# A change to a kernel

A Trainium2 kernel in raw Bass. Each change is traced through the code before it is run; then its result is given, and at the end why.

## The inputs

From the reference program:

~~~python
D_MODEL = 2048
BATCH = 1
SEQ = 256
DEPTH = 1
HEAD_DIM = 128
N_HEADS = D_MODEL // HEAD_DIM
N_FOX_HEADS = N_HEADS // 2
N_NSA_HEADS = N_HEADS - N_FOX_HEADS
NSA_GROUP = 4
NSA_KV_HEADS = N_NSA_HEADS // NSA_GROUP
D_MIX = (N_FOX_HEADS + N_NSA_HEADS) * HEAD_DIM
CMP_BLOCK = 32
CMP_STRIDE = 16
SLC_BLOCK = 64
SLC_TOPK = 16
WINDOW = 512
Q_BLOCK = 128
D_FF = -(-8 * D_MODEL // (3 * 256)) * 256
RMS_EPS = 1e-6
NEG_INF = -1e30
FORCE_SCORE = 1e9
FOX_W = N_FOX_HEADS * HEAD_DIM
NSA_W = N_NSA_HEADS * HEAD_DIM
KV_W = NSA_KV_HEADS * HEAD_DIM
IN_SPLITS = (FOX_W, FOX_W, FOX_W, N_FOX_HEADS, NSA_W, KV_W, KV_W, KV_W, KV_W, KV_W, KV_W, 3 * N_NSA_HEADS)
IN_WIDTH = sum(IN_SPLITS)
N_ATTN_HEADS = 8
ATTN_WIDTH = N_ATTN_HEADS * HEAD_DIM
N_CONV_GROUPS = 8
CONV_CH = N_CONV_GROUPS * HEAD_DIM
MIX_WIDTH = ATTN_WIDTH + CONV_CH
IN_COLS = 3 * ATTN_WIDTH + 2 * CONV_CH
CONV_K = 31
MOBA_BLOCK = 256
MOBA_TOPK = 3
Q_CHUNK = 128
N_MOD = 6
LN_EPS = 1e-5
NEG_INF_2 = -1e30
def setup_inputs(seed=0):
    out = dict(first_inputs(seed))
    for name, value in second_inputs(seed + 1).items():
        if name != "x":
            out[name + "_2"] = value
    return out
def setup_inputs(seed=0):
    import zlib
    import numpy as np
    out = dict(_drawn_inputs(seed))
    spreads = {}
    factors = {'attn_norm': 4.545,
     'fox_q_norm': 8.0,
     'fox_k_norm': 8.0,
     'nsa_q_norm': 8.0,
     'cmp_k_norm': 8.0,
     'slc_k_norm': 8.0,
     'win_k_norm': 8.0,
     'cmp_pos_k': 28.553,
     'cmp_pos_v': 7.786,
     'ffn_norm': 3.858,
     'mix_pre_g_2': 8.0,
     'mix_post_g_2': 181.127,
     'conv_b_2': 57.04,
     'conv_ln_g_2': 171.843,
     'conv_ln_b_2': 179.377,
     'ffn_pre_g_2': 182.105,
     'ffn_post_g_2': 200.0}
    for name, (base, spread) in spreads.items():
        noise = np.random.default_rng([zlib.crc32(name.encode()), seed]).standard_normal(out[name].shape)
        drawn = base * np.exp(spread * noise) if base else spread * noise
        out[name] = __import__('jax').numpy.asarray(drawn.astype(out[name].dtype))
    for name, factor in factors.items():
        out[name] = (out[name] * factor).astype(out[name].dtype)
    return out
~~~

## The kernel

This version passes the check below. Parts that the changes do not touch are left out, as marked.

~~~python
def build_two_blocks(nc, io, out):
    import concourse.bass as bass
    from concourse import mybir
    from contextlib import ExitStack
    import itertools
    F32, F32R = mybir.dt.float32, mybir.dt.float32r
    ACT = mybir.ActivationFunctionType
    ALU = mybir.AluOpType
    AX = mybir.AxisListType
    P = 128
    T, D = io["x"].shape[1], io["x"].shape[2]
    TT = T // P
    KD = D // P
# ... lines 14 to 18 left out
    CW = 512
# ... lines 20 to 26 left out
    CONV_K, CONV_CH = io["conv_w_2"].shape[1], io["conv_w_2"].shape[2]
    CONV_G = CONV_CH // P
# ... lines 29 to 32 left out
    W = {n: wview(n) for n in ("w_in", "w_out", "w_gate", "w_up", "w_down",
                               "w_in_2", "w_out_2", "w_gate_2", "w_up_2", "w_down_2", "ada_w_2")}
# ... lines 35 to 37 left out
    pending = []
    def chunk(w, n0, st, prev=None, k0=0, nu=NU, n_step=0, ada=None, **more):
        c = dict(w=w, n0=n0, n_step=n_step, st=st, prev=prev, k0=k0, nu=nu, C=pos["C"], U=pos["U"],
                 R=pos["R"], ada=None, keep=pending.pop() if pending else None, **more)
        if ada is not None and ada["half"] == 1:
            pending.append(dict(kind=ada["kind"], dst=ada["dst"], row=ada["row"]))
# ... lines 44 to 63 left out
    for i, (n0, cons) in enumerate(IN1):
        S_IN1.append(chunk("w_in", n0, "act", prev))
        prev = cons
        if i in CMP_BEHIND:
            CMP.append(dict(w=("cmp_w_k", "cmp_w_v")[len(CMP)], kind=len(CMP), U=pos["U"], R=pos["R"], C=None, nu=4,
                            prev=None, ada=None, keep=None))
# ... lines 70 to 73 left out
    assert IN1[SMALL_OUT - 1][1][0] == "value"
# ... lines 75 to 79 left out
    ada_blk, n_row, n_col = [0], [0], [0]
    def ada_pair(kind, col, dst, step=0, n=1):
        b = ada_blk[0]
        ada_blk[0] += n
        count = n_col if kind == "col" else n_row
        i = count[0]
        count[0] += n
        return [dict(kind=kind, col=col, dst=dst, blk=b, row=i, half=h, step=step) for h in range(2)]
    def out_pairs(w, dst, prev, ada, first):
        got = []
        for p in range(2):
            a = ada[p] or [None, None]
            for h in range(2):
                n = 2 * p + h
                got.append(chunk(w, n * CW, "mid", prev, ada=a[h], first=first if n == 0 else None))
                if w == "w_out" and n == 0:
                    pos["R"] -= HELD
                prev = ("add", dst, n, *(("sum", 1) if dst == "x" else ("gated_copy", 3)))
        return got, prev
    HELD = 4
    S_OUT1, prev = out_pairs("w_out", "x", None,
                             [ada_pair("row", 4 * CW * 2, 0), ada_pair("row", 4 * CW * 2 + CW, CW)], "mix1")
    LAST_OUT1 = prev
    def ffn(tag, dst, ada_list, f, prev=None):
        steps, pair0 = [], f * (FF // CW)
        groups = [4, 4, 3]
        assert sum(groups) * CW == FF
        done = 0
        al = list(ada_list)
        for g, n in enumerate(groups):
            def pair(j, trips, prev):
                a = [None, None]
                if al and al[0] is None:
                    al.pop(0)
                elif al:
                    blocks = [al.pop(0) for _ in range(min(trips, len(al)))]
                    assert len(blocks) == trips
                    st = blocks[1][1] - blocks[0][1] if trips > 1 else 0
                    assert all(blocks[q + 1][1] - blocks[q][1] == st and blocks[q + 1][0] == blocks[q][0]
                               for q in range(trips - 1))
                    a = ada_pair(blocks[0][0], blocks[0][1], blocks[0][2], st, trips)
                col = (done + j) * CW
                q = pair0 + done + j
                a1 = chunk("w_gate" + tag, col, "act", prev, n_step=CW, ada=a[0])
                a2 = chunk("w_up" + tag, col, "act", ("gate", q), n_step=CW, ada=a[1])
                if trips > 1:
                    for k, m in (("C", 2), ("U", 2 * NU), ("R", 2 * NU)):
                        pos[k] += m * (trips - 1)
                    if a[0]:
                        pos["A"] += 8 * (trips - 1)
                        pending[0]["row"] += trips - 1
                        pending[0]["dst"] += (trips - 1) * (4 if a[0]["kind"] == "col" else CW)
                    else:
                        assert a1["keep"] is None
                return [a1, a2], ("up", q, 4 * j)
            body, nxt = pair(0, 1, prev)
            steps += body
            j = 1
            while j < n:
                trips = 1
                while j + trips < n and (not al or pending and (len(al) > trips and al[trips][0] == al[0][0]
                                         and al[trips][1] - al[trips - 1][1] == CW)):
                    trips += 1
                if trips > 1:
                    body, _ = pair(j, trips, nxt)
                    steps.append(dict(loop=trips, body=body))
                else:
                    body, _ = pair(j, 1, nxt)
                    steps += body
                j += trips
                nxt = ("up", pair0 + done + j - 1, 4 * (j - 1))
            prev = nxt
            kc = 4 * n
            for p in range(2):
                a = [None, None]
                if al:
                    k_, c_, d_ = al.pop(0)
                    a = ada_pair(k_, c_, d_)
                for h in range(2):
                    m = 2 * p + h
                    steps.append(chunk("w_down" + tag, m * CW, "mid", prev, k0=4 * done, nu=kc // KPU, ada=a[h],
                                       pairs=pair0 + done + n, first="ffn" if m == 0 else None))
                    how = ("copy" if dst == "y" and g == 0 else "part", None)
                    if g == len(groups) - 1:
                        how = ("sum", 2) if dst == "x" else ("gated_sum", 5)
                    prev = ("add", dst, m, *how)
            done += n
# ... lines 167 to 176 stand in the diff
           (0, ("plain", "mq", 0)), (CW, ("plain", "mq", 4)), (2 * CW, ("plain", "mk", 0)),
           (3 * CW, ("plain", "mk", 4)), (4 * CW, ("value", "mv", 0)), (5 * CW, ("value", "mv", 4))]
    S_IN2 = []
    prev = None
    CONV_POOL = [1, 2, 3, 7]
    CONV_DVE = [g for g in range(CONV_G) if g not in CONV_POOL]
    CONV_A, CONV_B = 3, 5
    early = [(k, g) for k in range(CONV_K) for g in CONV_DVE if g < 4]
    late = [(k, g) for k in range(CONV_K) for g in CONV_DVE if g >= 4]
    PRODUCTS = ([(k, g) for k in range(1, CONV_K) for g in CONV_POOL if g < 4]
                + [(k, g) for k in range(1, CONV_K) for g in CONV_POOL if g >= 4])
    N_TMP = 8
    N_POOL_CONV = len(CONV_POOL) + len(PRODUCTS)
    PRODUCTS_EARLY = 2 * NU * (CONV_B - CONV_A)
    for i, (n0, cons) in enumerate(IN2):
        cv = []
        if CONV_A <= i < CONV_B:
            per = -(-len(early) // (CONV_B - CONV_A))
            cv = early[(i - CONV_A) * per:(i - CONV_A + 1) * per]
        if i >= CONV_B:
            per = -(-len(late) // (len(IN2) - CONV_B))
            cv = late[(i - CONV_B) * per:(i - CONV_B + 1) * per]
        prods = []
        if CONV_A <= i < CONV_B:
            per = PRODUCTS_EARLY // (CONV_B - CONV_A)
            prods = range((i - CONV_A) * per, (i - CONV_A + 1) * per)
        if i >= CONV_B:
            per = -(-(len(PRODUCTS) - PRODUCTS_EARLY) // (len(IN2) - CONV_B))
            prods = range(PRODUCTS_EARLY + (i - CONV_B) * per,
                          min(PRODUCTS_EARLY + (i - CONV_B + 1) * per, len(PRODUCTS)))
# ... lines 207 to 221 stand in the diff
    LAST_C = {"in1": C_IN1, "out1": S_OUT1[-1]["C"] + 1, "ffn1": S_FFN1[-1]["C"] + 1,
              "in2": S_IN2[-1]["C"] + 1, "out2": S_OUT2[-1]["C"] + 1, "ffn2": S_FFN2[-1]["C"] + 1}
    LAST_U = {"ffn1": S_FFN1[-1]["U"] + S_FFN1[-1]["nu"], "ffn2": S_FFN2[-1]["U"] + S_FFN2[-1]["nu"], "in1": U_IN1, "out2": S_OUT2[-1]["U"] + NU, "in2": S_IN2[-1]["U"] + NU}
    TAIL = S_FFN2[-1]
    assert TAIL["ada"] is None and TAIL["first"] is None
    BY_TILE = {S_FFN1[-1]["C"]: 1, S_OUT2[-1]["C"]: 2, TAIL["C"]: 3}
    HEADS = {S_IN1[0]["C"]: 0, S_IN2[0]["C"]: 2 * NU, S_FFN2[0]["C"]: 3 * NU}
    EARLY_HEAD = 3
    SQUARES = [(0, 0, q) for q in range(D // CW)]
    SQUARES += [(i, t, q) for i in (1, 2) for q in range(D // CW) for t in range(TT)]
    SQUARES += [(i, t, q) for q in range(D // CW) for i in (3, 4) for t in range(TT)]
    SQUARES += [(5, t, q) for q in range(D // CW) for t in range(TT)]
    SQ_AT = {key: n + 1 for n, key in enumerate(SQUARES)}
    TURNS = [c for _, c in IN1 if c[0] != "value"] + [c for _, c in IN2 if c[0] not in ("value", "keep_a")]
    NORMED = [c for _, c in IN1 if c[0] in ("normed", "kv")]
    consumer_of = {}
    def note(steps, last):
        for s in steps:
            for trip in range(s.get("loop", 1)):
                for c in s.get("body", [s]):
                    p = c["prev"]
                    C = c["C"] + 2 * trip
                    if p:
                        consumer_of[C - 1] = (p[0], p[1] + trip) if p[0] in ("gate", "up") else p
        consumer_of[C] = last
    note(S_IN1, LAST1)
    note(S_OUT1, LAST_OUT1)
    note(S_FFN1, LAST_FFN1)
    note(S_IN2, LAST2)
    note(S_OUT2, LAST_OUT2)
    note(S_FFN2, LAST_FFN2)
    READ, n_free = {}, [0, 0]
    for C in range(len(consumer_of)):
        p = consumer_of[C]
        if p[0] in ("gate", "up", "glu"):
# ... lines 257 to 273 left out
    with top:
# ... lines 275 to 283 left out
        x_res = sb("x_res", [P, TT, D])
# ... lines 285 to 287 left out
        conv_rows = sb("conv_rows", [CONV_K, CONV_CH], F32, begin)
# ... lines 289 to 316 left out
        conv_w_cols = sb("conv_w_cols", [P, CONV_G, CONV_K + 1])
# ... lines 318 to 322 left out
        sq_sum = sb("sq_sum", [P, 6, TT, D // CW])
# ... lines 324 to 330 left out
        x_dot_y = sb("x_dot_y", [P, TT, D // CW])
        filler("fill_small", 416 - 4 * TT * (D // CW))
# ... lines 333 to 386 left out
        gate_row1 = sb("gate_row1", [P, D], F32, B)
# ... lines 388 to 394 left out
        a_keep = sb("a_keep", [P, TT, CW], F32, Cs)
        uT = sb("uT", [P, CONV_G, CONV_K - 1 + T], F32, Cs)
# ... lines 397 to 409 left out
        y_acc = sb("y_acc", [P, TT, D], F32, Ds)
        gate_row2 = sb("gate_row2", [P, D], F32, Ds)
        ada_row = sb("ada_row", [P, CW], F32, Ds)
# ... lines 413 to 425 left out
        X_CUTS = [0, 256] + list(range(CW, D + 1, CW))
# ... lines 427 to 446 left out
        ada_bias_loaded, ada_used, ada_summed, ada_out = (sem("ada_bias_loaded"), sem("ada_used"),
                                                          sem("ada_summed"), sem("ada_out"))
# ... lines 449 to 465 left out
        uT_zero, conv_prod, conv_pool, conv_dve = sem("uT_zero"), sem("conv_prod"), sem("conv_pool"), sem("conv_dve")
# ... lines 467 to 500 left out
        def keep(eng, prev, t, put, done):
# ... lines 502 to 506 left out
            if kind == "glu":
                o = uT[:, 4 * prev[1]:4 * prev[1] + 4, CONV_K - 1 + t * P:CONV_K - 1 + (t + 1) * P]
# ... lines 509 to 527 left out
        def is_held(c, u):
            return c is S_OUT1[0] and u >= NU - HELD
# ... lines 530 to 540 left out
        def _(sp):
# ... lines 542 to 556 left out
            def slot_free(R, r, stride):
# ... lines 558 to 560 left out
                sp.wait_ge(lo_done, at((R if R < S_OUT1[0]["R"] + NU - HELD else R + HELD) + 1, r, stride))
            def ada_load(c, r, i):
# ... lines 563 to 566 left out
                if c is S_OUT2[0] and i == 0:
                    sp.wait_ge(conv_pool, N_POOL_CONV)
                k = a["half"] * 8 + 2 * i
                n0 = at(a["col"], r, a["step"])
                sp.dma_start(ada_raw[:, unit % 2], W["ada_w_2"][:, k:k + KPU, bass.ds(n0, CW)]).then_inc(
                    ada_loaded[unit % 2], 16)
                if a["half"] == 0 and i == 0:
# ... lines 574 to 576 left out
            def load(c, r):
                for u in range(c["nu"]):
# ... lines 579 to 588 left out
                    ada_at = ADA_LATE if c is S_OUT2[0] else ADA_FIRST if c is S_FFN1[0] else ADA_AT
# ... lines 590 to 601 left out
            c0 = S_OUT1[0]
# ... lines 603 to 611 left out
            def load_out1(c, r):
# ... lines 613 to 616 left out
                elif c is S_OUT1[1]:
# ... lines 618 to 632 left out
            run(S_OUT1, sp, load_out1)
            run(S_FFN1, sp, load)
            run(S_IN2, sp, load)
            run(S_OUT2, sp, load)
# ... lines 637 to 639 left out
            run(S_FFN2, sp, load)
            for h in range(2):
                sp.wait_ge(x_out, h + 1)
                sp.dma_start(out[0, 0:P, h * D // 2:(h + 1) * D // 2],
                             x_res[:, 0, h * D // 2:(h + 1) * D // 2]).then_inc(out_stored, 16)
            for n, (c0, c1) in enumerate(((0, 1024), (1024, 1536), (1536, D))):
# ... lines 646 to 649 left out
        def _(pool):
# ... lines 651 to 674 left out
            link(pool.iota(cmp_tab[:, :, :, :], pattern=pat, base=base, channel_multiplier=1,
                           allow_small_or_imprecise_dtypes=True))
            for h in range(NSA_H):
                slope = 2.0 ** (-8.0 * (h + 1) / NSA_H)
                link(pool.tensor_scalar(cmp_tab[:, :, h, :], cmp_tab[:, :, h, :], slope, None, ALU.mult))
            link(pool.affine_select(out=cmp_tab[:, :, :, :], in_=cmp_tab[:, :, :, :], pattern=pat,
                                    compare_op=ALU.is_ge, fill=BIG, base=base, channel_multiplier=1))
            link(pool.memset(cmp_ok[:, :, :], 1.0))
            link(pool.affine_select(out=cmp_ok[:, :, :], in_=cmp_ok[:, :, :], pattern=[pat[0], pat[2]],
                                    compare_op=ALU.is_ge, fill=0.0, base=base, channel_multiplier=1))
            pool.memset(ada_bias[:, :], 0.0).then_inc(tables_made, 1)
            pool.wait_ge(small_mm, 1)
            pool.memset(spread[:, :, :, :, :], 0.0).then_inc(spread_zero, 1)
            pool.wait_ge(cum_copied, 1)
            pool.wait_ge(cols_turned, 1)
            pool.wait_ge(ws_split, 1)
            for h in range(FOX_H):
                r0 = 32 * (h % 4)
                link(pool.partition_broadcast(tabs[:, h, :], cumT[r0:r0 + 1, h // 4, :]))
            for h in range(FOX_H):
                link(pool.tensor_tensor(near[:, h, :], mask[:, P:T], tabs[:, h, 0:P], ALU.subtract))
                pool.tensor_tensor(tabs[:, h, :], mask[:, :], tabs[:, h, :], ALU.subtract).then_inc(decay_made, 1)
                pool.wait_ge(decay_made, h + 1)
            pool.wait_ge(o_lo, N_OUT_1)
            link(pool.memset(mask2[:, :], 0.0))
            link(pool.affine_select(out=mask2[:, :], in_=mask2[:, :], pattern=[[-1, T]], compare_op=ALU.is_ge,
                                    fill=BIG, base=P, channel_multiplier=1))
            link(pool.memset(quads[:, :], 0.0))
            for a in range(4):
                ins = pool.affine_select(out=quads[:, :], in_=quads[:, :], pattern=[[0, 4], [-1, 32]],
                                         compare_op=ALU.not_equal, fill=1.0, base=-32 * a, channel_multiplier=1)
                if a < 3:
                    link(ins)
            ins.then_inc(quads_made, 1)
            def sum_row(i):
                pool.wait_ge(ada_used, 2 * ROW_AT[i])
# ... lines 711 to 719 stand in the diff
            for half in range(2):
                pool.wait_ge(turn_out_a, TURNS.index(("glu", half)) + 1)
                pool.wait_ge(turn_out_d, TURNS.index(("glu", half)) + 1)
                for g in [g for g in CONV_POOL if g // 4 == half]:
                    pool.tensor_scalar(convT[:, g, :], uT[:, g, 0:T], conv_w_cols[:, g, 0:1], cols[:, 86 + g:87 + g],
                                       ALU.mult, ALU.add).then_inc(conv_pool, 1)
                    done += 1
                    pool_at[g] = done
                for n, (k, g) in enumerate(PRODUCTS):
                    if g // 4 == half:
                        pool.wait_ge(conv_prod, n + 1)
                        pool.wait_ge(conv_pool, pool_at[g])
                        pool.tensor_tensor(convT[:, g, :], convT[:, g, :], conv_tmp[:, n % N_TMP, :],
                                           ALU.add).then_inc(conv_pool, 1)
                        done += 1
                        pool_at[g] = done
            pool.wait_ge(ln_mu, 1)
            for half in range(2):
                part = convT[:, half * CONV_G // 2:(half + 1) * CONV_G // 2, :]
                pool.tensor_tensor(part, part, conv_mu.unsqueeze(1).to_broadcast([P, CONV_G // 2, T]),
                                   ALU.subtract).then_inc(ln_sub, 1)
            pool.wait_ge(ln_sq, 2)
            for n, g in enumerate((CONV_G // 2, CONV_G // 4, CONV_G // 8)):
# ... lines 743 to 749 stand in the diff
            pe.wait_ge(ident_made, 5)
            pe.wait_ge(gain_loaded, 16)
            pe.transpose(MISC[0][:, 0:KD], rows0[0:KD, :], ident[0:KD, 0:KD]).then_inc(gain_turned, 1)
            def turn_params():
                pe.wait_ge(gain_ready, 1)
                pe.wait_ge(params_loaded, 16 * N_PARAM)
                pe.transpose(MISC[0][:, 0:110], rows0[0:110, :], ident[0:110, 0:110])
                pe.transpose(MISC[0][:, 128:192], rows1[:, :], ident[0:64, 0:64])
                for g in range(CONV_G):
                    ins = pe.transpose(MISC[1][:, 32 * g:32 * g + CONV_K], conv_rows[:, g * P:(g + 1) * P],
                                       ident[0:CONV_K, 0:CONV_K])
                ins.then_inc(cols_turned, 1)
            def turn_x(i):
                j = i % NU
                if i < NU:
                    pe.wait_ge(x_loaded[j if j < 2 else j // 2 + 1], 32)
                else:
                    wait_read(pe, S_OUT1[j // 2]["C"])
                if i >= 2:
                    pe.wait_ge(act_hi_done, i - 1)
                    pe.wait_ge(act_lo_done, i - 1)
                for c in range(KPU):
                    k = KPU * j + c
                    for t in range(TT):
                        ins = pe.transpose(TURN[i % 2][:, (c * TT + t) * P:(c * TT + t + 1) * P],
                                           x_res[:, t, k * P:(k + 1) * P], ident[:, :])
                ins.then_inc(xn_turned, 1)
            def keep_busy(n):
                for _ in range(n):
                    pe.matmul(TURN[1][:, 0:P], ident[:, :], ident[:, :], start=True, stop=True)
            def early_gemm(c):
                turn_x(0)
                turn_x(1)
                def after(u):
                    if u + 2 < NU:
# ... lines 785 to 799 left out
            def out1_gemm(c, r):
                if c is S_OUT1[3]:
# ... lines 802 to 818 left out
            def first_gemm(c, n):
                if n == 2:
                    wait_read(pe, S_FFN1[-1]["C"])
# ... lines 822 to 925 left out
            def gemm(c, r, before=lambda u: None, after=lambda u: None, units=None):
                C, nu = c["C"], c["nu"]
                by_tile = {TAIL["C"]: SPLIT_SLOTS}.get(C, 1) if C in BY_TILE else 0
                for u in units or range(nu):
                    if u == 0:
                        if c is S_OUT1[0] or c is S_OUT2[0]:
                            pe.wait_ge(reduced, 2 * (N_JOB1 if c is S_OUT1[0] else len(JOBS)))
# ... lines 933 to 936 left out
                    if c.get("first") == "mix2" and u < NU - CONV_G // KPU:
                        pe.wait_ge(o_lo, N_OUT_1 + KPU * (u + 1))
                    if c.get("first") == "mix2" and u >= NU - CONV_G // KPU:
                        pe.wait_ge(ln_lo, 1 if u < NU - CONV_G // KPU // 2 else 2)
                    if c.get("first") == "ffn":
# ... lines 942 to 956 left out
                    if u == 2 and (c is MOD_AT or c is S_IN2[1]):
                        half = 0 if c is MOD_AT else 1
# ... lines 959 to 961 left out
                        pe.wait_ge(ada_cols, (half + 1) * N_MOD)
                        pe.matmul(MISC[0][:, 0:w_cols], quads[:, :], col_part[:, half * w_cols:(half + 1) * w_cols],
# ... lines 964 to 1064 left out
            def compressed(i):
# ... lines 1066 to 1074 left out
                if i in (N_JOB1, N_JOB1 + 1):
                    gemm(S_OUT1[0], None, units=[i - N_JOB1])
# ... lines 1077 to 1083 left out
            gemm(S_OUT1[0], None, units=range(2, NU))
            run(S_OUT1[1:], pe, out1_gemm)
            gemm(S_FFN1[0], None, lambda u: pe.wait_ge(act_lo_done, NU + u + 1),
                 lambda u: turn_x(NU + u + 4) if u in (2, 3) else None)
            run(S_FFN1[1:], pe, gemm)
            first_gemm(S_IN2[0], 2)
            run(S_IN2[1:-1], pe, gemm)
# ... lines 1091 to 1096 left out
            def layer_norm(i):
# ... lines 1098 to 1100 left out
                if i in (len(JOBS), len(JOBS) + 1):
                    gemm(S_OUT2[0], None, units=[i - len(JOBS)])
            gemm(S_IN2[-1], None, after=mean_sum)
            attend(N_JOB1, len(JOBS), probT2, layer_norm)
            gemm(S_OUT2[0], None, units=range(2, NU))
            run(S_OUT2[1:], pe, gemm)
            first_gemm(S_FFN2[0], 3)
            run(S_FFN2[1:], pe, gemm)
        @block.scalar
        def _(act):
# ... lines 1111 to 1120 left out
            def root(i):
                act.wait_ge(ms_ready, i + 1)
                act.activation(std[:, i, :], mean_sq[:, i, :], ACT.Sqrt, bias=consts[:, 0:1],
                               scale=1.0 / D).then_inc(std_ready, 1)
# ... lines 1125 to 1205 left out
                                       scale=1.0 / HD).then_inc(kc_std, 1)
                split(c, r, before, after=after)
            def out1_split(c, r):
                split(c, r, after=lambda u: tile_hi(NU + u - 4) if c is S_OUT1[3] and u >= 4 else None)
            def ffn1_split(c):
                def after(u):
                    if u < 2:
                        tile_hi(NU + u + 4)
                    if u >= 6:
                        tile_hi(NU + u)
                    if u == 5:
                        root(1)
                        act.wait_ge(rstd_ready, 2)
                split(c, None, after=after)
            def pre(prev, C, r):
                if prev is None:
                    return
                A_, free = acc(C - 1), acc_free[(C - 1) % 2]
                kind = prev[0]
                if kind == "gate":
                    q = prev[1]
                    if q >= 1:
                        act.wait_ge(h_ready, at(2 * q, r, 2))
                    for t in range(TT):
                        g = rstd[:, 1, t:t + 1] if q < FF // CW else 1.0
                        act.activation(ysb[:, t, :], A_[t][:, :], ACT.Silu, scale=g).then_inc(sig_ready, 1)
                elif kind == "add" and prev[3] == "gated_copy":
                    for t in range(TT):
                        square(prev[4], t, prev[2], A_[t][:, :])
                elif kind == "value":
                    for t in range(TT):
                        ins = act.activation(vals[prev[1]][:, t, prev[2]:prev[2] + HPC, :].rearrange("p h d -> p (h d)"),
                                             A_[t][:, :], ACT.Copy, scale=rstd[:, 0, t:t + 1] if prev[1] == "fv" else 1.0)
                        if t == TT - 1:
                            ins.then_inc(free, 1)
# ... lines 1241 to 1246 stand in the diff
                            ins.then_inc(free, 1)
                elif kind == "glu":
                    for t in range(TT):
                        act.activation(zsb[:, t, :], A_[t][:, :], ACT.Sigmoid).then_inc(glu_sig, 1)
                elif kind == "plain":
                    i = TURNS.index(prev)
                    if i >= 1:
                        act.wait_ge(turned, i)
                    for t in range(TT):
                        ins = act.activation(ysb[:, t, :], A_[t][:, :], ACT.Copy,
                                             scale=rstd[:, 0, t:t + 1] if prev[1] == "kcvc" else 1.0)
                        if t == TT - 1:
                            ins.then_inc(free, 1)
                elif kind in ("normed", "kv"):
                    k = HPC if kind == "normed" else NSA_G
                    m = NORMED.index(prev)
                    for t in range(TT):
                        if kind == "kv":
                            act.activation(vals["vs" if prev[1] == "ks" else "vw"][:, t, :, :].rearrange(
                                "p h d -> p (h d)"), A_[t][:, NSA_G * HD:], ACT.Copy, scale=rstd[:, 0, t:t + 1])
                        for h in range(k):
                            link(act.activation(zsb[:, t, h * HD:(h + 1) * HD], A_[t][:, h * HD:(h + 1) * HD],
                                                ACT.Square, scale=rstd[:, 0, t:t + 1],
                                                accum_out=head_ss[:, t * HPC + h:t * HPC + h + 1]))
                    if m >= 1:
                        act.wait_ge(head_sq, m)
                    act.activation(head_std[:, :], head_ss[:, :], ACT.Sqrt, bias=consts[:, 0:1],
                                   scale=1.0 / HD).then_inc(head_std_ready, 1)
            def finished_squares(prev, C):
                if prev is None or prev[0] != "add" or prev[4] is None or prev[3] == "gated_copy":
                    return
                _, dst, n, _, i = prev
                wait_read(act, C - 1)
                for t in range(TT):
                    d = x_res if dst == "x" else y_acc
                    square(i, t, n, d[:, t, n * CW:(n + 1) * CW])
            def post(prev, C, r):
# ... lines 1284 to 1296 left out
                keep(act, prev, 0, lambda o, s, g: act.activation(o, s, ACT.Copy, scale=g), turn_out_a)
            def product(n):
# ... lines 1299 to 1304 left out
                act.activation(conv_tmp[:, n % N_TMP, :], uT[:, g, k:k + T], ACT.Copy,
                               scale=conv_w_cols[:, g, k:k + 1]).then_inc(conv_prod, 1)
            def split(c, r, before=lambda u: None, units=None, after=lambda u: None):
                prods = list(c.get("products", []))
                for u in units or range(c["nu"]):
# ... lines 1310 to 1320 left out
                    for _ in range(-(-len(prods) // (c["nu"] - u))):
                        product(prods.pop(0))
                    if u == 3:
                        pre(c["prev"], c["C"], r)
                    if u == (3 if c is S_FFN1[0] else 5):
                        finished_squares(c["prev"], c["C"])
                    if u == 5 and c in S_OUT2[1:]:
# ... lines 1328 to 1372 left out
            def compressed(i):
# ... lines 1374 to 1380 left out
                early_split(S_OUT1[0], i, N_JOB1)
            attend(0, N_JOB1, probT1, row_min1, row_sum1, compressed)
            split(S_OUT1[0], None, units=range(EARLY, NU))
            run(S_OUT1[1:], act, out1_split)
            ffn1_split(S_FFN1[0])
            run(S_FFN1[1:], act, split)
            root_table()
            split(S_IN2[0], None, units=range(EARLY_HEAD))
            for t in range(TT):
                last_square(LAST_FFN1, LAST_C["ffn1"], t)
            root(2)
            first_split(S_IN2[0], 2)
            run(S_IN2[1:], act, split)
            def layer_norm(i):
# ... lines 1395 to 1397 left out
                if i in (N_JOB1 + 2, N_JOB1 + 3):
                    half = i - N_JOB1 - 2
                    part = slice(half * CONV_G // 2, (half + 1) * CONV_G // 2)
                    act.wait_ge(ln_sub, half + 1)
# ... lines 1402 to 1406 left out
                early_split(S_OUT2[0], i, len(JOBS))
                if i == len(JOBS) + 1:
                    conv_hi(0)
            def conv_hi(half):
                g0, g1 = half * CONV_G // 2, (half + 1) * CONV_G // 2
                act.wait_ge(ln_y, half + 1)
# ... lines 1413 to 1419 left out
            split(S_OUT2[0], None, units=[EARLY])
            conv_hi(1)
            split(S_OUT2[0], None, units=range(EARLY + 1, NU))
            run(S_OUT2[1:], act, split)
            root_table()
            split(S_FFN2[0], None, units=range(EARLY_HEAD))
            for t in range(TT):
                last_square(LAST_OUT2, LAST_C["out2"], t)
            root(3)
            for t in range(TT):
# ... lines 1430 to 1433 left out
                square(4, t, 3, y_acc[:, t, D - CW:D])
            root(4)
            first_split(S_FFN2[0], 3)
            run(S_FFN2[1:], act, split)
            root_table()
            for t in range(TT):
                last_square(LAST_FFN2, LAST_C["ffn2"], t)
                act.wait_ge(ms_end, t + 1)
                act.activation(std[:, 5, t:t + 1], mean_sq[:, 5, t:t + 1], ACT.Sqrt, bias=consts[:, 0:1],
                               scale=1.0 / D).then_inc(std_end, 1)
        @block.vector
        def _(dve):
# ... lines 1446 to 1455 left out
            def mean_root(i):
                dve.wait_ge(ss_act, SQ_AT[i, 0 if i == 0 else TT - 1, D // CW - 1])
# ... lines 1458 to 1461 left out
            def first_split(c, n):
# ... lines 1463 to 1509 left out
                if n == 3:
                    dve.wait_ge(x_new, 2 * D // CW)
# ... lines 1512 to 1547 left out
            def in1_split(c, r):
# ... lines 1549 to 1551 left out
                def after(u):
# ... lines 1553 to 1562 left out
                    if c is S_IN1[1] and u == 6:
# ... lines 1564 to 1566 left out
                        dve.tensor_copy(conv_w_cols[:, :, 0:CONV_K],
                                        MISC[1][:, 0:32 * CONV_G].rearrange("p (g k) -> p g k", k=32)[
                                            :, :, 0:CONV_K]).then_inc(cols_ready, 1)
# ... lines 1570 to 1621 left out
            def out1_split(c, r):
                split(c, r, after=lambda u: tile_lo(NU + u - 4) if c is S_OUT1[3] and u >= 4 else None)
# ... lines 1624 to 1700 left out
            def post(prev, C, r):
# ... lines 1702 to 1714 left out
                keep(dve, prev, 1, lambda o, s, g: dve.tensor_scalar(o, s, g, None, ALU.mult), turn_out_d)
            conv_n, conv_at = [0], {}
            def conv_step(k, g):
# ... lines 1718 to 1723 left out
                src, wk = uT[:, g, k:k + T], conv_w_cols[:, g, k:k + 1]
# ... lines 1725 to 1728 left out
                else:
                    o = part if k < CONV_K - 1 else convT[:, g, :]
# ... lines 1731 to 1733 left out
            def ada_step(c, r, i):
# ... lines 1735 to 1737 left out
                for kk in range(KPU):
                    k = a["half"] * 8 + 2 * i + kk
                    w = ada_raw[:, unit % 2, kk, :]
                    cc = c_act[:, k:k + 1]
                    if k == 0:
                        if a["kind"] == "col":
                            dve.wait_ge(ada_summed, 2)
                        elif a["row"] >= 1:
                            dve.wait_ge(ada_summed, at(a["row"], r, 1))
# ... lines 1747 to 1752 left out
                if a["kind"] == "col" and a["half"] == 1 and i == 3:
                    dve.wait_ge(ada_used, at(2 * unit + 2, r, 16))
                    dve.transpose(ada_t[:, :], ada_acc[:, :]).then_inc(ada_turned, 1)
                    dve.wait_ge(ada_turned, at(a["row"] + 1, r, 1))
                    w_cols = CW // 32
                    dve.tensor_reduce(col_part[:, bass.ds(at(w_cols * a["row"], r, w_cols), w_cols)],
                                      ada_t[:, :].rearrange("p (b i) -> p b i", i=32), AX.X, ALU.add).then_inc(
                        ada_cols, 1)
            def ada_keep(a, r):
                if a["kind"] == "col":
                    return
                dve.wait_ge(ada_summed, at(a["row"] + 1, r, 1))
                row = gate_row1 if a["kind"] == "row" else gate_row2
                o = row[:, bass.ds(at(a["dst"], r, CW), CW)]
                dve.tensor_tensor(o, ada_row[:, :], o, ALU.mult).then_inc(ada_out, 1)
            def mods(half):
                n = 2 * KD
                dve.wait_ge(mods_summed, half + 1)
                for q in range(4):
                    ins = dve.tensor_copy(mod_cols[32 * q:32 * q + 32, half * n:(half + 1) * n],
                                          MISC[0][32 * q:32 * q + 32, 0:4 * n].rearrange("p (n q) -> p n q", q=4)[:, :, q])
                link(ins)
                sh, sc = half * n, half * n + KD
                dve.tensor_copy(norm_shift[:, 2 + half, :], mod_cols[:, sh:sh + KD])
                link(dve.scalar_tensor_tensor(norm_scale[:, 2 + half, :], mod_cols[:, sc:sc + KD], 1.0,
                                              cols[:, (2 + half) * KD:(3 + half) * KD], ALU.add, ALU.mult))
            def split(c, r, before=lambda u: None, after=lambda u: None, units=None):
                nu = c["nu"]
                conv = list(c.get("conv", []))
                for u in units or range(nu):
# ... lines 1783 to 1792 left out
                    for _ in range(-(-len(conv) // (nu - u))):
                        conv_step(*conv.pop(0))
                    ada_at = ADA_AT
                    if c is S_OUT1[0] or c is S_OUT2[0]:
                        ada_at = ADA_LATE
                    if c is S_FFN1[0]:
# ... lines 1799 to 1801 left out
                    if u == 2 and c is S_OUT1[2]:
                        dve.wait_ge(gate_loaded, 16)
                    if u == 7 and (c is MOD_AT or c is S_IN2[1]):
                        mods(0 if c is MOD_AT else 1)
                    if u == 2 and c["keep"]:
                        ada_keep(c["keep"], r)
# ... lines 1808 to 1917 left out
            for w in (1, 2, 4, 8, 16):
                link(dve.tensor_scalar(along[:, w:2 * w], along[:, 0:w], float(w), None, ALU.add))
            link(dve.transpose(across, along))
            dve.wait_ge(ident_made, 1)
            for q in range(4):
                quad = slice(32 * q, 32 * q + 32)
                dve.tensor_tensor(ident[quad, quad], along[quad, :], across[quad, :], ALU.is_equal).then_inc(ident_made, 1)
            dve.wait_ge(ident_made, 5)
            dve.wait_ge(gain_turned, 1)
            dve.tensor_copy(norm_scale[:, 0, :], MISC[0][:, 0:KD]).then_inc(gain_ready, 1)
            dve.wait_ge(gain_ready, 1)
            run_in1(dve, in1_split, lambda c: split(c, None))
            dve.wait_ge(gates_ready, 1)
            dve.wait_ge(cmp_exp, 1)
            probs4 = cmp_prob[:, :, :].rearrange("p (t h) n -> p t h n", t=TT)
            link(dve.tensor_tensor(probs4, probs4, cmp_ok[:, :, :].unsqueeze(2).to_broadcast([P, TT, NSA_H, 32]),
                                   ALU.mult))
            link(dve.tensor_reduce(cmp_sum[:, :], cmp_prob[:, :, :], AX.X, ALU.add))
            link(dve.tensor_scalar(cmp_sum[:, :], cmp_sum[:, :], 1e-30, None, ALU.max))
            link(dve.reciprocal(cmp_min[:, :], cmp_sum[:, :]))
            link(dve.tensor_tensor(cmp_min[:, :].rearrange("p (t h) -> p t h", t=TT),
                                   cmp_min[:, :].rearrange("p (t h) -> p t h", t=TT),
                                   gates[:, :, :].rearrange("p t (h b) -> p t h b", b=3)[:, :, :, 0], ALU.mult))
            dve.tensor_tensor(cmp_prob[:, :, :], cmp_prob[:, :, :],
                              cmp_min[:, :].unsqueeze(2).to_broadcast([P, TT * NSA_H, 32]), ALU.mult).then_inc(cmp_p, 1)
            def compressed(i):
                early_split(S_OUT1[0], i, N_JOB1)
            attend(0, N_JOB1, row_min1, row_sum1, row_inv1, compressed)
            dve.wait_ge(c_ready, 1)
            split(S_OUT1[0], None, units=range(EARLY, NU))
            run(S_OUT1[1:], dve, out1_split)
            ffn1_split(S_FFN1[0])
            run(S_FFN1[1:], dve, split)
            split(S_IN2[0], None, units=range(2))
            for t in range(TT):
                last_add(LAST_FFN1, LAST_C["ffn1"], t)
# ... lines 1954 to 1959 stand in the diff
                    dve.wait_ge(ln_std, 1)
                    dve.reciprocal(conv_rs[:, :], conv_rs[:, :]).then_inc(ln_d, 1)
                early_split(S_OUT2[0], i, len(JOBS))
                if i == len(JOBS) + 1:
                    dve.wait_ge(ln_d, 1)
                    for half in range(2):
                        part = convT[:, half * CONV_G // 2:(half + 1) * CONV_G // 2, :]
                        dve.tensor_tensor(part, part, conv_rs[:, :].unsqueeze(1).to_broadcast([P, CONV_G // 2, T]),
                                          ALU.mult).then_inc(ln_y, 1)
            def conv_lo(half):
                k0, k1 = half * CONV_G // 2, (half + 1) * CONV_G // 2
                dve.wait_ge(ln_hi, half + 1)
                dve.tensor_tensor(mid_lo[:, CONV_G + k0:CONV_G + k1, :], convT[:, k0:k1, :],
                                  mid_hi[:, CONV_G + k0:CONV_G + k1, :].bitcast(F32), ALU.subtract).then_inc(
                    ln_lo, 1)
            dve.wait_ge(conv_pool, N_POOL_CONV)
            dve.wait_ge(conv_dve, len(early) + len(late))
            dve.tensor_reduce(conv_part, convT[:, :, :].rearrange("p g t -> p t g"), AX.X, ALU.add).then_inc(ln_part, 1)
            dve.wait_ge(ln_sum, 1)
            dve.tensor_scalar(conv_mu, MISC[0][:, 0:T], 1.0 / CONV_CH, None, ALU.mult).then_inc(ln_mu, 1)
            attend(N_JOB1, len(JOBS), row_min2, row_sum2, row_inv2, layer_norm)
            conv_lo(0)
            split(S_OUT2[0], None, units=[EARLY])
            conv_lo(1)
# ... lines 1984 to 1991 stand in the diff
            dve.wait_ge(ss_act, SQ_AT[3, 1, 3])
            dve.tensor_reduce(mean_sq[:, 3, :], sq_sum[:, 3, :, :], AX.X, ALU.add).then_inc(ms_ready, 1)
            last_add(LAST_OUT2, LAST_C["out2"], 1)
            dve.wait_ge(std_ready, 4)
            dve.reciprocal(rstd[:, 3, :], std[:, 3, :]).then_inc(rstd_ready, 1)
            dot(1, 3)
            dve.wait_ge(rstd_ready, 4)
            r3, dots, r3_sq, both, own, total = (rstd[:, 3, :], head_ss[:, 0:2], head_ss[:, 2:4], head_ss[:, 4:6],
                                                 head_rstd[:, 0:2], head_rstd[:, 2:4])
            link(dve.tensor_reduce(dots, x_dot_y[:, :, :], AX.X, ALU.add))
            link(dve.tensor_tensor(dots, dots, r3, ALU.mult))
            link(dve.scalar_tensor_tensor(both, dots, 2.0, mean_sq[:, 2, :], ALU.mult, ALU.add))
            link(dve.tensor_tensor(r3_sq, r3, r3, ALU.mult))
            dve.wait_ge(ss_act, SQ_AT[4, 1, 3])
            link(dve.tensor_reduce(own, sq_sum[:, 4, :, :], AX.X, ALU.add))
            link(dve.tensor_tensor(total, own, r3_sq, ALU.mult))
            link(dve.tensor_tensor(total, total, both, ALU.add))
            dve.tensor_scalar(mean_sq[:, 4, :], total, 0.0, None, ALU.max).then_inc(ms_ready, 1)
            gated_add(0)
            dve.wait_ge(std_ready, 5)
            dve.reciprocal(rstd[:, 4, :], std[:, 4, :]).then_inc(rstd_ready, 1)
            dve.wait_ge(rstd_ready, 5)
            dve.wait_ge(gate_loaded, 32)
            first_split(S_FFN2[0], 3)
            run(S_FFN2[1:], dve, split)
            q3 = slice(D - CW, D)
            for t in range(TT):
                last_add(LAST_FFN2, LAST_C["ffn2"], t)
                dve.wait_ge(ss_act, SQ_AT[5, t, 3])
                dve.tensor_tensor(y_acc[:, t, q3], y_acc[:, t, q3], gate_row2[:, q3], ALU.mult).then_inc(y_gated, 1)
                dve.tensor_reduce(mean_sq[:, 5, t:t + 1], sq_sum[:, 5, t, :], AX.X, ALU.add).then_inc(ms_end, 1)
                dve.wait_ge(std_end, t + 1)
                dve.reciprocal(rstd[:, 5, t:t + 1], std[:, 5, t:t + 1]).then_inc(rstd_end, 1)
                dve.wait_ge(rstd_end, t + 1)
                dve.wait_ge(y_gated, TT * (D // CW) - 1 + t)
                if t == 0:
                    gated_out(0, 0, 1024)
                    gated_out(0, 1024, D)
                else:
                    gated_out(1, 0, 1024)
                    gated_out(1, 1024, 1536)
                    gated_out(1, 1536, D)
INPUTS = ["x", "attn_norm", "w_in", "fox_forget_bias", "fox_q_norm", "fox_k_norm", "nsa_q_norm", "cmp_k_norm",
          "slc_k_norm", "win_k_norm", "cmp_pos_k", "cmp_pos_v", "cmp_w_k", "cmp_w_v", "w_out", "ffn_norm",
          "w_gate", "w_up", "w_down", "c_2", "ada_w_2", "ada_b_2", "mix_pre_g_2", "mix_post_g_2", "w_in_2",
          "conv_w_2", "conv_b_2", "conv_ln_g_2", "conv_ln_b_2", "w_out_2", "ffn_pre_g_2", "ffn_post_g_2",
          "w_gate_2", "w_up_2", "w_down_2"]
def kernel(**inputs):
# ... lines 2040 to 2045 left out
    for name in INPUTS:
        a = np.ascontiguousarray(inputs[name])
        arrays[f"in_{name}"] = a
        io[name] = nc.dram_tensor(f"in_{name}", a.shape, mybir.dt.from_np(a.dtype), kind="ExternalInput").ap()
# ... lines 2050 to 2054 left out
~~~

## The check

Each version is built for the chip and then run in the instruction-level simulator with its race detector on. The run must end, and the outputs must be finite and agree with the reference within bounds. A version can fail by a data race, a semaphore race, a deadlock, NaN or inf, wrong values, a read of memory that it has not written, or a refusal by the build. The simulator fills memory that was never written with NaN and refuses most reads of bytes that still belong to an earlier tile.

## Change 1, to the kernel above

~~~diff
--- before.py
+++ after.py
@@ -167,10 +167,11 @@
         return steps, prev
     col_blocks = [("col", part * D + q * CW, (i * 4 + q) * 4) for i, part in enumerate((0, 1, 3, 4))
                   for q in range(4)]
-    S_FFN1, LAST_FFN1 = ffn("", "x", col_blocks, 0, LAST_OUT1)
+    S_FFN1, LAST_FFN1 = ffn("", "x", col_blocks + [("row", 2 * D + 2 * CW, 2 * CW)], 0, LAST_OUT1)
+    KEEP_FFN1 = pending.pop()
     assert not pending
     N_MOD = n_col[0] // 2
-    assert n_row[0] == 2
+    assert n_row[0] == 3
     MOD_AT = next(c for c in S_FFN1 if "loop" not in c and c["ada"] and c["ada"]["row"] >= N_MOD)
     IN2 = [(3 * 1024, ("keep_a", 0)), (4 * 1024, ("glu", 0)), (3 * 1024 + CW, ("keep_a", 1)),
            (4 * 1024 + CW, ("glu", 1)),
@@ -207,15 +208,16 @@
         S_IN2.append(chunk("w_in_2", n0, "act", prev, conv=cv, products=prods))
         prev = cons
     LAST2 = prev
-    S_OUT2, LAST_OUT2 = out_pairs("w_out_2", "y", None, [ada_pair("row", 2 * D + q * CW, q * CW) for q in (2, 3)], "mix2")
-    KEEP_OUT2 = pending.pop()
+    S_OUT2, LAST_OUT2 = out_pairs("w_out_2", "y", None, [ada_pair("row", 2 * D + 3 * CW, 3 * CW), None], "mix2")
+    assert not pending
+    N_ROW1 = n_row[0]
     S_FFN2, LAST_FFN2 = ffn("_2", "y", [None] + [("row2", 5 * D + q * CW, q * CW) for q in range(4)], 1)
     ROW_AT = {}
-    for s_ in S_OUT1 + S_OUT2 + S_FFN2:
+    for s_ in S_OUT1 + S_FFN1 + S_OUT2 + S_FFN2:
         for trip in range(s_.get("loop", 1)):
             for c_ in s_.get("body", [s_]):
                 a_ = c_["ada"]
-                if a_ and a_["half"] == 1:
+                if a_ and a_["half"] == 1 and a_["kind"] != "col":
                     ROW_AT[a_["row"] + trip] = a_["A"] + 8 * trip + 4
     assert sorted(ROW_AT) == list(range(n_row[0]))
     C_IN1 = len(S_IN1)
@@ -711,9 +713,9 @@
                 if i >= 1:
                     pool.wait_ge(ada_out, i)
                 pool.partition_all_reduce(ada_row[:, :], ada_acc[:, :], P, bass.bass_isa.ReduceOp.add).then_inc(ada_summed, 1)
-            for i in range(2):
+            pool.memset(uT[:, :, 0:CONV_K - 1], 0.0).then_inc(uT_zero, 1)
+            for i in range(3):
                 sum_row(i)
-            pool.memset(uT[:, :, 0:CONV_K - 1], 0.0).then_inc(uT_zero, 1)
             pool.wait_ge(uT_zero, 1)
             pool_at = {}
             done = 0
@@ -743,7 +745,7 @@
                 pool.tensor_tensor(conv_sq[:, 0:g, :], conv_sq[:, 0:g, :], conv_sq[:, g:2 * g, :],
                                    ALU.add).then_inc(ln_add, 1)
                 pool.wait_ge(ln_add, n + 1)
-            for i in range(2, len(ROW_AT)):
+            for i in range(3, len(ROW_AT)):
                 sum_row(i)
         @block.tensor
         def _(pe):
@@ -1241,6 +1243,8 @@
                 elif kind == "keep_a":
                     if prev[1] >= 1:
                         act.wait_ge(glu_ready, 2 * prev[1])
+                    else:
+                        act.wait_ge(ada_out, KEEP_FFN1["row"] + 1)
                     for t in range(TT):
                         ins = act.activation(a_keep[:, t, :], A_[t][:, :], ACT.Copy)
                         if t == TT - 1:
@@ -1954,6 +1958,7 @@
             mean_root(2)
             dve.wait_ge(uT_zero, 1)
             first_split(S_IN2[0], 2)
+            ada_keep(KEEP_FFN1, None)
             run(S_IN2[1:], dve, split)
             def layer_norm(i):
                 if i == len(JOBS) + 1:
@@ -1984,8 +1989,7 @@
             split(S_OUT2[0], None, units=range(EARLY + 1, NU))
             run(S_OUT2[1:], dve, split)
             split(S_FFN2[0], None, units=range(EARLY_HEAD - 1))
-            ada_keep(KEEP_OUT2, None)
-            dve.wait_ge(ada_out, KEEP_OUT2["row"] + 1)
+            dve.wait_ge(ada_out, N_ROW1)
             split(S_FFN2[0], None, units=[EARLY_HEAD - 1])
             last_add(LAST_OUT2, LAST_C["out2"], 0)
             dot(0, 3)
~~~

### Trace

**Step 1. The hunks in order.**
- `S_FFN1` gets a 17th ada block, `("row", 2*D + 2*CW, 2*CW)`. `KEEP_FFN1` is popped and `n_row` must be 3.
- `S_OUT2` carries one row block (3) and `None`. `N_ROW1` is new. `ROW_AT` also scans `S_FFN1`, without the col blocks.
- Pool: the memset of the `uT` pad and `uT_zero` move ahead of the row sums, and `sum_row(2)` moves ahead of the conv. These touch `ada_acc`, `ada_row`, `ada_summed`.
- Pool: the late loop starts at 3.
- ACT: `keep_a` 0 waits `ada_out` >= `KEEP_FFN1["row"] + 1`.
- DVE: `ada_keep(KEEP_FFN1, None)` follows `first_split(S_IN2[0], 2)`.
- DVE: the keep inside the head of `S_FFN2` goes, and the wait there becomes `N_ROW1`.

**Step 2. Does the 17th block find a place, and do the loops keep their trips?** D_FF is 22*256 = 5632, so there are 11 column pairs in groups of 4, 4 and 3. Each group adds two down pairs: 11 + 6 = 17 places. Group 0 takes blocks 0 to 5, group 1 takes 6 to 11, group 2 takes 12 to 16. In group 0 at j=1, blocks 1, 2, 3 are CW apart, giving trips 3. In group 1 at j=1, block 7 to 8 jumps from part 1 to part 3, so trips 1; at j=2, blocks 8 and 9 loop. In group 2 at j=1, `al` holds 13, 14, 15 and row; trips reaches 2 and `j + trips < n` stops it, so the row block is never compared. Down p=1 pops the row block, where there was nothing before.

**Step 3. Build asserts.** Chunk m=2 pops the keep of col block 15. Chunk m=3 has half 1 and appends `dict(kind, dst, row=2)`. `KEEP_FFN1` takes it and `assert not pending` holds. `n_row` is 2 + 1 = 3. `N_MOD` is 16//2 = 8. `MOD_AT` is the first unlooped chunk with row >= 8, down p=0 of group 1 (block 10); the row pair has row 2 and cannot match. In `S_OUT2`, row 3 sits on chunks n=0 and n=1, n=2 pops it as keep, and `ada[1] or [None, None]` accepts `None`. `pending` is empty, as the new assert asks. `ffn("_2")` starts with an empty `pending` in both versions, so its loops do not change. `N_ROW1` is 4.

**Step 4. `ROW_AT`.** Assuming four units per half, as the `+ 4` and `+ 8 * trip` imply, OUT1 takes 16 units and the cols 128. Row 2, half 1 has A = 148, so `ROW_AT[2]` = 152 and Pool waits `ada_used` >= 304. Row 3 gives 160, so 320. Without the kind filter col rows would overwrite keys 0 to 15; `a_["kind"] != "col"` prevents it. Keys 0 to 7 satisfy the sorted assert.

**Step 5. Can an ada half fit in the last down chunk?** There nu is 12//2 = 6. Block 15 already rides on down p=0 of the same group, with nu = 6 and the same `ADA_AT`. All four steps of a half therefore have a place there, and the same rule serves m=2 and m=3.

**Step 6. Accumulator reuse.** Does row 2 overwrite `ada_acc` while col 15 is read? Col 15 ends with the transpose followed by `dve.wait_ge(ada_turned, at(a["row"] + 1, r, 1))`, so that read is complete. For row 2, k=0 waits `ada_summed` >= 2, which rows 0 and 1 meet. Row 3's k=0 waits `ada_summed` >= 3, so the Pool reduction of row 2 has finished reading. Between them no other ada block exists in `S_IN2`.

**Step 7. `ada_row` reuse.** `sum_row(2)` waits `ada_out` >= 2. Row 1's keep is attached to `S_FFN1[0]`, so it arrives. `sum_row(3)` waits `ada_out` >= 3, the new keep. The order write, read, write is closed for rows 1, 2, 3.

**Step 8. Is there a cycle?** Pool: memset, sums 0 and 1, then 304 increments from DVE's FFN1 stream, then sum 2. DVE at the head of `S_IN2` waits `uT_zero`, given early now, then finishes `first_split`, then waits `ada_summed` >= 3. Nothing in that Pool path needs `S_IN2`. ACT waits `ada_out` >= 3 only in `pre` of `S_IN2[1]` at u=3, while DVE issues the keep before `run(S_IN2[1:])`. PE may stall for the accumulator but owes the keep nothing. Pool's conv then waits `turn_out_a`, downstream of the keep. No cycle appears.

**Step 9. Aliasing of `ada_row` (scope Ds) with `a_keep` and `uT` (scope Cs).** The layout is left out. If `ada_row` lies on `a_keep`, ACT's write waits `ada_out` >= 3, incremented on completion of the DVE read. If it lay on `uT`, would `sum_row(2)` spoil the zeroed pads? One group of `uT` is 286*4 = 1144 bytes and `ada_row` is 2048, so any full overlap touches a pad. In the version before, Pool zeroed pads directly after `sum_row(1)`, while DVE's `ada_keep` of row 1 read `ada_row` on `ada_summed` 2 alone. That would be an unordered pair the race detector reports, and that version passed. A full overlap with `uT` is therefore excluded.

**Step 10. The earlier memset.** It now runs after `o_lo` >= `N_OUT_1` and the quads chain instead of after OUT1's ada work. Could the pad bytes still be read in OUT1? Attention outputs are split by then, which covers the attention operands. Held weights of `S_OUT1[0]` (u >= 4) are read later, and where they lie is left out. The printed lines show no overlap, so a remainder of risk stays. In the other direction, nothing printed writes the pads between the memset and the conv: glu writes start at column `CONV_K - 1`.

**Step 11. `ada_raw` against `conv_tmp`.** SP's `conv_pool` wait for `S_OUT2[0]` hints that they share bytes. Row 2's last reads of `ada_raw` now come at the end of FFN1. ACT's products start in chunk `CONV_A` = 3, after its `ada_out` >= 3 wait, which implies `ada_used` >= 304 through Pool. The next ada load is at `S_OUT2[0]`, where that SP wait remains.

**Step 12. Removed and moved waits at `S_OUT2`.** Row 3's keep runs in `S_OUT2[2]` at u=2 and waits `ada_summed` 4; Pool reaches `sum_row(3)` after the layer-norm adds, which precede DVE's end of `attend`. `ada_out` becomes 4 and `dve.wait_ge(ada_out, N_ROW1)` is met before the gated adds. `gate_row1[:, 1024:1536]` is multiplied once, after `gate_loaded` 16 was seen in `S_OUT1[2]`. The bias block number for row 2 is 2 + 16 = 18, the same count as before.

**Step 13. Weighing.** No printed line gives a fault. The riskiest new access is the Pool write of `ada_row` for row 2 near the reuse of Cs space; `act.wait_ge(ada_out, KEEP_FFN1["row"] + 1)` closes it for `a_keep`. What stays open is the memset of the `uT` pads during OUT1, over a layout not printed; a data race there would be the first fault. The forecast is that the version passes.

Verdict before the run: it passes the check (chance of passing: 77 in 100).

### Result

The version passed the check. It also gave the right result on a Trainium2 chip.

## Why change 1 passed

A near version failed with a data race:

~~~text
RaceCondition: Single-core race (core 0)
WRITE(a_keep) without proper synchronization with prior op READ(ada_row) which is DVE instruction #1206, but this WRITE is only synchronized with DVE instructions through #1202.
Prior Instruction I-19646 : DVE TensorTensor wait:S[ada_summed]>=3 out=[dt.float32@gate_row1_set+1024:[[2048, 128], [1, 512]]] in=[dt.float32@ada_row_set:[[512, 128], [1, 512]], dt.float32@gate_row1_set+1024:[[2048, 128], [1, 512]]] op=AluOpType.mult  update:S[ada_out]++1
Current Instruction I-15196 : ACT Activation out=[dt.float32@a_keep_set:[[1024, 128], [1, 512]]] in=[dt.float32@bank2_set:[[512, 128], [1, 512]], 0, 1, 0] func=ActivationFunctionType.Copy 
~~~

From that version to this one:

~~~diff
--- before.py
+++ after.py
@@ -209,5 +209,4 @@
         prev = cons
     LAST2 = prev
-    S_IN2[1]["keep"] = KEEP_FFN1
     S_OUT2, LAST_OUT2 = out_pairs("w_out_2", "y", None, [ada_pair("row", 2 * D + 3 * CW, 3 * CW), None], "mix2")
     assert not pending
@@ -1245,4 +1244,6 @@
                     if prev[1] >= 1:
                         act.wait_ge(glu_ready, 2 * prev[1])
+                    else:
+                        act.wait_ge(ada_out, KEEP_FFN1["row"] + 1)
                     for t in range(TT):
                         ins = act.activation(a_keep[:, t, :], A_[t][:, :], ACT.Copy)
@@ -1958,4 +1959,5 @@
             dve.wait_ge(uT_zero, 1)
             first_split(S_IN2[0], 2)
+            ada_keep(KEEP_FFN1, None)
             run(S_IN2[1:], dve, split)
             def layer_norm(i):
~~~

The easiest break is the row-2 gate product, which now falls next to the first `a_keep` write. DVE reads `ada_row` in `dve.tensor_tensor(o, ada_row[:, :], o, ALU.mult).then_inc(ada_out, 1)`, and ACT then copies the first `keep_a` accumulator into `a_keep`.

The near version's message pairs exactly these accesses: DVE #1206, after `wait:S[ada_summed]>=3`, reads `ada_row_set` with `update:S[ada_out]++1`. The ACT write of `a_keep_set` was synchronized with DVE only through #1202. The message thus shows that the two tensors share bytes, although their addresses are not printed.

In that version the keep was hung on `S_IN2[1]`, where the split runs it at u == 2, and ACT's `keep_a` 0 had no wait for it. Here `act.wait_ge(ada_out, KEEP_FFN1["row"] + 1)` requires 3, the increment of that very read. The keep also moves ahead of `run(S_IN2[1:], dve, split)`. That move alone adds no wait on ACT; whether it would put the read behind a DVE increment that ACT already waits for cannot be told from the printed lines, and it was not run alone.

The wait can be met. Pool sums row 2 before the conv, and neither that sum nor the keep depends on ACT's `a_keep` copy.

The deciding rule comes from the message: an overlapping write must be synchronized with the prior read. The architecture page agrees that engines synchronize only through semaphores.

The trace in hindsight. Step 9 decided it: if `ada_row` lies on `a_keep`, the ACT wait on `ada_out` >= 3 covers the read. Step 8 showed that the wait can be met.

Step 8 has one slip: 304 is the cumulative `ada_used` threshold, of which 32 increments come from OUT1 and 272 from FFN1, so the FFN1 stream does not give 304. Its finding of no cycle stands. Recounted: 11 + 6 = 17 ada places, half 1 of row 2 at A = 148, Pool waits of 304 and 320, `ROW_AT` keys 0 to 7, `N_ROW1` of 4.

Steps 9, 10 and 11 rested on left-out layout: the `uT` placement, the held weights, and the `ada_raw` and `conv_tmp` sharing inferred from a wait. The near message confirms only the `a_keep` and `ada_row` overlap. The simulator pass settles the pad-memset doubt of steps 10 and 13 for the checker; the separate chip run gave the right result.

To carry over. When a last read of a small buffer is moved next to a phase whose buffers may share its bytes, check that the first writer on another engine waits on the semaphore which that read itself increments; moving the read earlier on its own queue adds no wait on the other engine, and helps only if the read then precedes an increment which that engine already waits for, directly or through another engine.
